# A change to a kernel

A Trainium2 kernel in raw Bass. Each change is traced through the code before it is run; then its result is given, and at the end why.

## The inputs

From the reference program:

~~~python
D_MODEL = 1024
BATCH = 1
SEQ = 512
DEPTH = 1
CHUNK = 64
D_MIX = D_MODEL
N_GROUPS = 4
GROUP_W = D_MIX // N_GROUPS
HEAD_DIM = 64
FOX_HEADS = GROUP_W // HEAD_DIM
FOX_DH = HEAD_DIM
Q_BLOCK = 128
FOX_BIAS_INIT = 2.0
GDN_HEADS = GROUP_W // HEAD_DIM
GDN_DK = HEAD_DIM
GDN_DV = HEAD_DIM
GDN_CONV = 4
HG_HEADS = GROUP_W // HEAD_DIM
HG_DK = HEAD_DIM
HG_DV = HEAD_DIM
HG_KW = HG_HEADS * HG_DK
GLA_HEADS = GROUP_W // HEAD_DIM
GLA_DV = HEAD_DIM
GLA_DK = HEAD_DIM // 2
GLA_KW = GLA_HEADS * GLA_DK
GLA_RANK = 16
GLA_NORM = 16.0
LA_BLOCK = 16
D_FF = ((8 * D_MODEL // 3 + 255) // 256) * 256
FFN_CONV = 3
EPS = 1e-6
IN_SIZES = (
    3 * GROUP_W, FOX_HEADS,
    3 * GROUP_W, GDN_HEADS, GDN_HEADS, GROUP_W,
    HG_KW, HG_KW, GROUP_W, GROUP_W,
    2 * GLA_KW, GROUP_W, GLA_RANK, GROUP_W,
)
IN_COLS = sum(IN_SIZES)
DEPTH_2 = 2
N_CONV_LAYERS = DEPTH_2 // 2
N_MLA_LAYERS = DEPTH_2 - N_CONV_LAYERS
CONV_WIDTH = 3
V_HEAD_DIM = 128
N_HEADS = D_MODEL // V_HEAD_DIM
def setup_inputs(seed=0):
    out = dict(first_inputs(seed))
    for name, value in second_inputs(seed + 1).items():
        if name != "x":
            out[name + "_2"] = value
    return out
def setup_inputs(seed=0):
    import zlib
    import numpy as np
    out = dict(_drawn_inputs(seed))
    spreads = {}
    factors = {'fox_b_f': 17.342,
     'gla_b_gk': 4.251,
     'ffn_conv_b': 3.886,
     'conv_norm_g_2': 4.487,
     'conv_ffn_norm_g_2': 27.13,
     'kv_norm_g_2': 40.593,
     'kv_latent_norm_g_2': 47.072,
     'mla_norm_g_2': 41.852,
     'mla_q_norm_g_2': 41.572,
     'mla_ffn_norm_g_2': 39.276,
     'final_norm_g_2': 7.994}
    for name, (base, spread) in spreads.items():
        noise = np.random.default_rng([zlib.crc32(name.encode()), seed]).standard_normal(out[name].shape)
        drawn = base * np.exp(spread * noise) if base else spread * noise
        out[name] = jnp.asarray(drawn.astype(out[name].dtype))
    for name, factor in factors.items():
        out[name] = (out[name] * factor).astype(out[name].dtype)
    return out
~~~

## The kernel

This version passes the check below. Parts that the changes do not touch are left out, as marked.

~~~python
import numpy as np
import concourse.bass as bass
from concourse import mybir
from contextlib import ExitStack
F32 = mybir.dt.float32
F32R = mybir.dt.float32r
I32 = mybir.dt.int32
ALU = mybir.AluOpType
ACT = mybir.ActivationFunctionType
AX = mybir.AxisListType
P = 128
T = 512
D = 1024
KT = D // P
TT = T // P
DH = 64
FF = 2816
FT = FF // P
THIRDS = ((0, 8), (8, 7), (15, 7))
GC = 64
# ... lines 21 to 26 left out
UNIT = KT * P
RAW = 4
PARTS = 2
_LEVELS = [1, 2, 4, 8, 16, 32]
_COLS = {}
def _lay():
    at = 0
# ... lines 34 to 48 left out
        at, n = _COLS[name]
# ... lines 50 to 92 left out
FIRST = {}
# ... lines 94 to 120 left out
        for part in range(3):
# ... lines 122 to 129 left out
    for part in range(2):
# ... lines 131 to 140 left out
LOADED = []
# ... lines 142 to 145 left out
class Steps:
    def __init__(self, sems, known):
        self.sems, self.known = sems, known
        self.count = dict.fromkeys(sems, 0)
        self.at, self.banks, self.ring, self.last = {}, {}, 0, {}
    def step(self, engine, name):
        assert name not in self.at, name
        self.count[engine] += 1
        self.at[name] = (engine, self.count[engine])
        return self.sems[engine], 1
    def after(self, name):
        if self.known is None:
            return self.sems["dve"], 1
        engine, value = self.known.at[name]
        return self.sems[engine], value
# ... lines 161 to 164 left out
        before = self.last.get(b)
        self.last[b] = key
        return b, before
    def bank(self, key):
        return self.known.banks[key] if self.known else 0
TILE0, NORM0, PAIR0, GATED0, XPART0 = {}, {}, {}, {}, {}
_tiles = _pairs = _gates = 0
for _s in ["w_out", "ffn1_up", "ffn1_down", "conv_in", "conv_out", "ffn2_up", "ffn2_down", "w_o", "ffn3_up", "ffn3_down"]:
    TILE0[_s] = _tiles
    if _s == "conv_in" or _s.endswith("_up"):
        _n = KT if _s == "conv_in" else FT
        PAIR0[_s], GATED0[_s] = _pairs, _gates
        _tiles += (3 if _s == "conv_in" else 2) * _n
        _pairs += _n
        _gates += 0 if _s == "conv_in" else _n
    else:
        NORM0[_s] = KT * len(NORM0)
        _tiles += KT
# ... lines 183 to 188 stand in the diff
    with ctx:
        def sb(name, shape, dt=F32, c=ctx):
            return c.enter_context(nc.sbuf_tensor(name, shape, dt))
        def sem(name):
            return ctx.enter_context(nc.semaphore(name))
        xT = sb("xT", [P, KT, T])
        xhi = sb("xhi", [P, KT, T], F32R)
        xlo = sb("xlo", [P, KT, T], F32R)
        raw = sb("raw", [P, RAW, UNIT])
        whi = sb("whi", [P, PARTS, UNIT], F32R)
        wlo = sb("wlo", [P, PARTS, UNIT], F32R)
# ... lines 200 to 202 left out
        sq = sb("sq", [P, 2, T])
        ssq = sb("ssq", [P, T])
        rs = sb("rs", [P, T])
        xg = sb("xg", [P, 2, T])
        stat = sb("stat", [P, 4, 4])
        credit = sb("credit", [P, 112])
        ps = ctx.enter_context(nc.psum_tensor("ps", [P, 8, T], F32))
        NRING = 6
        def acc(tile):
            return ps[:, tile % 2, :]
        def ring(b):
            return ps[:, 2 + b, :]
        def C(name):
            at, n = _COLS[name]
            return cst[:, at:at + n]
        def par(name, k=0):
            return pcol[:, _ROWS[name][0] + k:_ROWS[name][0] + k + 1]
        def tile_of(buf, m):
            return buf[:, bass.ds(m, 1), :].rearrange("p o t -> p (o t)")
        S = Steps({e: sem(f"{e}_steps") for e in ("pe", "act", "dve", "pool")}, known)
        step, after = S.step, S.after
        unit_loaded = [sem(f"unit_loaded{i}") for i in range(RAW)]
        hi_split, lo_split, unit_used = sem("hi_split"), sem("lo_split"), sem("unit_used")
        acc_free = sem("acc_free")
        x_hi, x_lo, squared, summed = sem("x_hi"), sem("x_lo"), sem("squared"), sem("summed")
# ... lines 228 to 233 stand in the diff
        pos_loaded, stored = sem("pos_loaded"), sem("stored")
        v, a, g, t_ = nc.vector, nc.scalar, nc.gpsimd, nc.tensor
        def f32(ap):
            return ap.bitcast(F32)
        def pe_ring(pe, key):
            b, before = S.take_bank(key, NRING)
            if before is not None:
                pe.wait_ge(*after(f"{before} taken"))
            return ring(b)
        def full(eng, key):
            eng.wait_ge(*after(f"{key} full"))
            return ring(S.bank(key))
        def unit_view(buf, u):
            _, kt, n, _ = UNITS[u]
            return buf[:, u % (RAW if buf is raw else PARTS), 0:kt * n].rearrange("p (k c) -> p k c", c=n)
        def is_past(u, i, per):
            return u + (per * i if isinstance(i, int) else 0) >= len(UNITS)
        def in_loop(value, i, per):
            return value if i is None else value + per * i
        def load_unit(sp, u):
            name, kt, n, pieces = UNITS[u]
            if u >= RAW:
                sp.wait_ge(lo_split, u - RAW + 1)
            at = 0
            for r0, c0, m in pieces:
                dst = unit_view(raw, u)[:, :, at:at + m]
                src = A[name][r0:r0 + kt * P, c0:c0 + m].rearrange("(k p) c -> p k c", p=P)
                sp.dma_start(dst, src).then_inc(unit_loaded[u % RAW], 16)
                at += m
        def load_loop(sp, stage, n_units, per, col):
            with sp.Fori(0, n_units // per) as i:
                for j in range(per):
# ... lines 266 to 268 left out
                    sp.wait_ge(lo_split, u - RAW + 1 + per * i)
                    src = A[name][r0:r0 + kt * P, bass.ds(col(i, j), n)].rearrange("(k p) c -> p k c", p=P)
                    sp.dma_start(unit_view(raw, u), src).then_inc(unit_loaded[u % RAW], 16)
        def elements(u, i, per):
            units = [UNITS[u]] + ([UNITS[u + per]] if i is not None and u + per < len(UNITS) else [])
            return max(kt * n for _, kt, n, _ in units)
        def split_hi(act, u, i=None, per=0):
            if is_past(u, i, per):
                return
            n = elements(u, i, per)
            act.wait_ge(unit_loaded[u % RAW], in_loop(LOADED[u], i, 16 * per // RAW))
            if u >= PARTS:
                act.wait_ge(unit_used, in_loop(u - PARTS + 1, i, per))
            a.activation(whi[:, u % PARTS, 0:n], raw[:, u % RAW, 0:n], ACT.Copy).then_inc(hi_split, 1)
        def split_lo(dve, u, i=None, per=0, e=v):
            if is_past(u, i, per):
                return
            n = elements(u, i, per)
            dve.wait_ge(hi_split, in_loop(u + 1, i, per))
            e.tensor_tensor(wlo[:, u % PARTS, 0:n], raw[:, u % RAW, 0:n], f32(whi[:, u % PARTS, 0:n]),
                            ALU.subtract).then_inc(lo_split, 1)
        def passes(out, wh, wl, xh, xl, first, last):
            t_.matmul(out, wh, xh, start=first, stop=False)
# ... lines 292 to 305 stand in the diff
            if ks is None or ks[1] == kt:
                last.then_inc(*(step("pe", full) if full else (unit_used, 1)))
        def pe_sum(pe, name, n0):
            out = pe_ring(pe, f"{name} sum")
            pe.wait_ge(summed, n0 + KT + 2)
            t_.matmul(out, C("ones"), ssq[:, :], start=True, stop=True).then_inc(*step("pe", f"{name} sum full"))
        def act_rstd(act, name, width, out, columns=T, table=True):
            key = f"{name} sum"
            if table:
                a.preload_act_table_set("natural_log_exp_and_others")
            bank = full(act, key)[:, 0:columns]
            a.activation(out, bank, ACT.Ln, scale=1.0 / width, bias=C("eps")).then_inc(*step("act", f"{key} taken"))
            act.wait_ge(*after(f"{key} taken"))
            a.activation(out, out, ACT.Exp, scale=-0.5).then_inc(*step("act", f"{name} rstd"))
        def dve_scale(dve, name, tiles, src, gain, hi, lo, rstd, r, before=None, unit=None):
            def low(k):
                dve.wait_ge(*after(f"{name} hi{k}"))
                v.tensor_tensor(lo[:, k, :], xg[:, k % 2, :], f32(hi[:, k, :]),
                                ALU.subtract).then_inc(*step("dve", f"{name} lo{k}"))
            dve.wait_ge(*after(rstd))
            if before:
                dve.wait_ge(*after(before))
            for k in range(tiles):
                if k >= 2:
                    dve.wait_ge(*after(f"{name} lo{k - 2}"))
# ... lines 331 to 343 left out
        def act_gained(act, name, k):
            a.activation(tile_of(xT if name == "final_norm_g_2" else xhi, k), tile_of(xT, k), ACT.Copy,
                         scale=gain_of(name, k)).then_inc(x_hi, 1)
# ... lines 347 to 359 left out
        def parts_of(name):
            return lambda pe, k: pe.wait_ge(x_lo, XPART0[name] + k + 1)
# ... lines 362 to 370 left out
        def pe_residual(pe, stage, thirds, x, ready, order=None):
            per, np_, tiles = round_of(thirds)
            parts = THIRDS if thirds else ((0, KT),)
            n0 = TILE0[stage]
            regained = x[0] is xhi
            def body(i, last, begin=0):
                for j in range(begin, per):
                    m, part = divmod(j, np_)
                    reads = last and j == per - 1
                    if part == 0:
                        pe.wait_ge(acc_free, n0 + m + 1 + tiles * i)
                    product(pe, FIRST[stage] + j, m, i, per, x, parts[part][0], part == 0, part == np_ - 1,
                            ready if m == 0 else None, order=None if reads else order, reads=reads)
            if x[0] is c_hi:
                for m, ks in ((0, (0, KT - 1)), (1, (0, KT // 2)), (0, (KT - 1, KT)), (1, (KT // 2, KT))):
                    if ks[0] == 0:
                        pe.wait_ge(acc_free, n0 + m + 1)
                    product(pe, FIRST[stage] + m, m, x=x, ready=ready if m == 0 else None, ks=ks)
                body(0, False, 2)
            with pe.Fori(x[0] is c_hi, KT // tiles - regained) as i:
                body(i, False)
            if regained:
                body(KT // tiles - 1, True)
        def act_residual(act, stage, thirds, gain, following=None):
            per, np_, tiles = round_of(thirds)
# ... lines 396 to 418 left out
        def dve_residual(dve, stage, thirds, gain, following=None):
# ... lines 420 to 463 left out
        def pe_up(pe, stage, name, gain, residual):
            n0 = TILE0[stage]
            def body(i, first):
                for j in range(4):
                    pe.wait_ge(acc_free, n0 + j + 1 + 4 * i)
                    product(pe, FIRST[stage] + j, j, i, 4, ready=parts_of(gain) if first and j == 0 else None)
                    if first and j == 0:
                        pe_sum(pe, name, NORM0[residual])
            body(0, True)
            with pe.Fori(1, FT // 2) as i:
                body(i, False)
        def act_up(act, stage, conv, h_hi, zS, yg, yu):
            u0, p0, n0 = FIRST[stage], PAIR0[stage], TILE0[stage]
            a.preload_act_table_set("silu_and_others")
            with act.Fori(0, FT // 2) as i:
                for j in range(4):
                    pair, is_up = j // 2, j % 2
                    m = pair + 2 * i
                    split_hi(act, u0 + j + 2, i, 4)
                    if conv:
                        mt = m + FT * is_up
                        act.wait_ge(prod_done, p0 + pair + 1 + 2 * i)
                        act.wait_ge(acc_free, n0 + j + 3 + 4 * i)
                        a.activation((yu if is_up else yg)[:, pair, :], zS[:, is_up, :], ACT.Identity,
                                     scale=ffn_w(2, mt), bias=ffn_b(mt)).then_inc(tap_done, 1)
                        if is_up:
                            act.wait_ge(conv_done, j + 2 + 4 * i)
                            a.activation(yg[:, pair, :], yg[:, pair, :], ACT.Silu).then_inc(gated, 1)
                    elif not is_up:
                        act.wait_ge(acc_free, n0 + j + 3 + 4 * i)
                        a.activation(yg[:, pair, :], zS[:, 0, :], ACT.Silu).then_inc(gated, 1)
                    if is_up:
                        act.wait_ge(prod_done, p0 + pair + 3 + 2 * i)
                        a.activation(tile_of(h_hi, m), xg[:, pair, :], ACT.Copy).then_inc(prod_hi, 1)
        def dve_up(dve, stage, conv, rstd, zS, yg, yu):
            u0, p0, n0 = FIRST[stage], PAIR0[stage], TILE0[stage]
            dve.wait_ge(*after(rstd))
            with dve.Fori(0, FT // 2) as i:
                for j in range(4):
                    pair, is_up = j // 2, j % 2
                    z = zS[:, is_up, :]
                    dve.wait_ge(unit_used, u0 + j + 1 + 4 * i)
                    if conv:
                        dve.wait_ge(conv_done, j + 1 + 4 * i)
                    else:
                        dve.wait_ge(prod_done, p0 + pair + 2 + 2 * i)
                    v.tensor_tensor(z, acc(j), rs[:, :], ALU.mult).then_inc(acc_free, 1)
                    split_lo(dve, u0 + j + 2, i, 4)
                    dve.wait_ge(acc_free, n0 + j + 3 + 4 * i)
                    if conv:
                        y, mt = (yu if is_up else yg)[:, pair, :], pair + 2 * i + FT * is_up
                        dve.wait_ge(tap_done, j + 1 + 4 * i)
                        v.scalar_tensor_tensor(y[:, 1:T], z[:, 0:T - 1], ffn_w(1, mt), y[:, 1:T], ALU.mult,
                                               ALU.add).then_inc(tap2_done, 1)
                        dve.wait_ge(tap2_done, j + 1 + 4 * i)
                        v.scalar_tensor_tensor(y[:, 2:T], z[:, 0:T - 2], ffn_w(0, mt), y[:, 2:T], ALU.mult,
                                               ALU.add).then_inc(conv_done, 1)
                    if is_up:
                        if conv:
                            dve.wait_ge(conv_done, j + 3 + 4 * i)
                        dve.wait_ge(gated, GATED0[stage] + pair + 1 + 2 * i)
# ... lines 525 to 530 stand in the diff
                for m in range(2):
                    pool.wait_ge(prod_hi, p0 + m + 1 + 2 * i)
                    g.tensor_tensor(tile_of(h_lo, m + 2 * i), xg[:, m, :], f32(tile_of(h_hi, m + 2 * i)),
                                    ALU.subtract).then_inc(prod_lo, 1)
        def pe_conv_in(pe):
            n0 = TILE0["conv_in"]
            def body(i, first):
                for j in range(12):
                    pe.wait_ge(acc_free, n0 + j + 1 + 12 * i)
                    product(pe, FIRST["conv_in"] + j, j, i, 12,
                            ready=parts_of("conv_norm_g_2") if first and j == 0 else None)
                    if first and j == 0:
                        pe_sum(pe, "conv norm", NORM0["ffn1_down"])
            body(0, True)
            with pe.Fori(1, KT // 4) as i:
                body(i, False)
        def act_conv_in(act, h_hi, zS, yS):
            u0, p0 = FIRST["conv_in"], PAIR0["conv_in"]
            with act.Fori(0, KT // 4) as i:
                for j in range(12):
                    m, part = divmod(j, 3)
                    split_hi(act, u0 + j + 2, i, 12)
                    if part == 2:
                        act.wait_ge(acc_free, TILE0["conv_in"] + j + 3 + 12 * i)
                        act.wait_ge(prod_done, p0 + m + 1 + 4 * i)
                        a.activation(yS[:, m % 2, :], zS[:, m % 2, :], ACT.Copy,
                                     scale=gain_of("conv_w_2", 2 * KT + m + 4 * i)).then_inc(tap_done, 1)
                        act.wait_ge(prod_done, p0 + m + 3 + 4 * i)
                        a.activation(tile_of(h_hi, m + 4 * i), xg[:, m % 2, :], ACT.Copy).then_inc(prod_hi, 1)
        def dve_conv_in(dve, bS, cS, zS, yS, r2):
            u0, p0, n0 = FIRST["conv_in"], PAIR0["conv_in"], TILE0["conv_in"]
            dve.wait_ge(*after("conv norm rstd"))
            v.tensor_tensor(r2[:, :], rs[:, :], rs[:, :], ALU.mult).then_inc(*step("dve", "conv norm rstd^2"))
            dve.wait_ge(*after("conv norm rstd^2"))
            with dve.Fori(0, KT // 4) as i:
                for j in range(12):
                    m, part = divmod(j, 3)
# ... lines 568 to 580 left out
                    c0 = 2 * FT + 2 * m + 8 * i
# ... lines 582 to 712 left out
        def pe_in(pe, u, ks=None):
# ... lines 714 to 721 left out
        def act_copy_in(act, u, dst, scale=1.0):
# ... lines 723 to 738 left out
        def dve_silu(dve, name, x, scale=1.0):
# ... lines 740 to 744 left out
        def act_head_norm(act, name, src, ready, scale, n=0):
# ... lines 746 to 767 left out
        def dve_head_norm(dve, name, src, gain, which=None):
# ... lines 769 to 894 left out
        HALF_T = T // 2
# ... lines 896 to 1181 left out
        def pe_la(pe, nm, also, unit):
            L = LA[nm]
# ... lines 1184 to 1278 left out
        def dve_la_setup(dve, nm):
            L = LA[nm]
# ... lines 1281 to 1301 left out
        def dve_la(dve, nm, also):
            L = LA[nm]
# ... lines 1304 to 1454 left out
        def attn_pe(pe, tag, heads, logits, values, PT, ready, between=None):
# ... lines 1456 to 1483 left out
        def attn_act(act, tag, heads, PT, each=None, start=None, behind=None):
# ... lines 1485 to 1513 left out
        def attn_dve(dve, tag, heads, each, between=None, behind=None):
# ... lines 1515 to 1559 left out
        def pe_fox(pe):
            def ready(pe, h):
# ... lines 1562 to 1600 left out
        def dve_fox(dve):
# ... lines 1602 to 1610 left out
            def gate(m):
# ... lines 1612 to 1614 left out
            for i in range(2):
                dve.wait_ge(*after(f"fox out rs{i}"))
# ... lines 1617 to 1626 left out
        def act_mix(act, tiles):
            for m in tiles:
                act.wait_ge(*after(f"mix{m}"))
                a.activation(xhi[:, m, :], mixT[:, m, :], ACT.Copy).then_inc(*step("act", f"mix hi{m}"))
        def dve_mix(dve, tiles):
            for m in tiles:
                dve.wait_ge(*after(f"mix hi{m}"))
                v.tensor_tensor(xlo[:, m, :], mixT[:, m, :], f32(xhi[:, m, :]),
                                ALU.subtract).then_inc(*step("dve", f"mix lo{m}"))
        mixers.close()
        ffn = ctx.enter_context(ExitStack())
        h_hi = sb("h_hi", [P, FT, T], F32R, ffn)
# ... lines 1639 to 1644 stand in the diff
        bS, cS, vS, yS = (sb(n, [P, 2, T], F32, conv) for n in ("bS", "cS", "vS", "yS"))
        r2 = sb("r2", [P, T], c=conv)
        conv.close()
        mla = ctx.enter_context(ExitStack())
        kn = sb("kn", [P, NH2, T], c=mla)
# ... lines 1650 to 1654 left out
        latent = ctx.enter_context(ExitStack())
# ... lines 1656 to 1661 left out
        ang, wrap = sb("ang", [P, 2, T], c=latent), sb("wrap", [P, T], c=latent)
        turns = sb("turns", [P, T], I32, latent)
        latent.close()
        attn = ctx.enter_context(ExitStack())
        PB["mla"] = sb("mla_P", [P, 4, T], c=attn)
# ... lines 1667 to 1677 stand in the diff
        for _g in range(2):
            MLA_TILES += [f"qp{2 * _g + p}" for p in range(2)] + [f"qn{4 * _g + h}" for h in range(4)]
        tile_no = {n: i for i, n in enumerate(MLA_TILES)}
        def mla_acc(name):
            return acc(tile_no[name])
# ... lines 1683 to 1685 left out
        def pe_latent_sum(pe, name, n):
            out = pe_ring(pe, f"{name} sum")
# ... lines 1688 to 1691 left out
        def act_latent_square(act, name, x, k, ready):
            act.wait_ge(*after(ready))
            a.activation(squares[name][:, k, :], x[:, k, :], ACT.Square).then_inc(*step("act", f"{name} square{k}"))
        def pe_mla(pe):
# ... lines 1696 to 1712 left out
            for h in range(NH2):
                pe_mla_wait(pe, f"kn{h}")
                product(pe, u + h // 4, tile_no[f"kn{h}"], x=(lhi, llo),
                        ready=(lambda pe, k: pe.wait_ge(*after(f"lat lo{k}"))) if h == 0 else None,
                        cols=P * (h % 4), full=f"kn{h} full" if h % 4 < 3 else None)
                if h == 3:
                    pe_latent_sum(pe, "cq", 3)
            for gr in range(2):
                pe.wait_ge(lo_split, u + 2 + gr + 1)
                wh, wl = (unit_view(b, u + 2 + gr) for b in (whi, wlo))
# ... lines 1723 to 1730 left out
            for gr in range(2):
                for p in range(2):
                    name = f"qp{2 * gr + p}"
                    pe_mla_wait(pe, name)
                    product(pe, u + 3 * gr, tile_no[name], x=(chi, clo), cols=P * p, full=f"{name} full" if p == 0 else None,
                            ready=(lambda pe, k: pe.wait_ge(*after(f"cq lo{k}"))) if name == "qp0" else None)
# ... lines 1737 to 1748 left out
            def ready(pe, h):
# ... lines 1750 to 1912 left out
        HALF = D // 2
# ... lines 1914 to 1939 left out
        def act_final(act):
            act_rstd(act, "final norm", D, final_rstd, TT)
            act.wait_ge(*after("final norm rstd"))
            for half, t in HALVES:
                if t % 2 == 0:
                    a.activation(fin[:, t, half * HALF:(half + 1) * HALF], final_full(act, half, t), ACT.Copy,
                                 scale=stat[:, t, 0:1]).then_inc(*step("act", f"final{half}{t} taken"))
# ... lines 1947 to 1953 left out
        def sp_final(sp):
            for half, t in HALVES:
                sp.wait_ge(*after(f"final{half}{t} taken"))
                cols = slice(half * HALF, (half + 1) * HALF)
# ... lines 1958 to 1963 left out
        def _(sp):
# ... lines 1965 to 1969 left out
            def up(i, j):
# ... lines 1971 to 1989 left out
        def _(pool):
# ... lines 1991 to 2003 left out
            pool_fox(pool)
            pool_load_again(pool)
            pool_residual(pool, "w_out", "mix1")
            pool_products(pool, "ffn1_up", FT, h_hi, h_lo)
# ... lines 2008 to 2018 stand in the diff
            pe_load(pe)
            for u in range(12):
                pe_in(pe, u)
            pe.wait_ge(cst_loaded, 16)
# ... lines 2023 to 2057 left out
            pe_fox(pe)
            pe_residual(pe, "w_out", False, (xhi, xlo), lambda pe, k: pe.wait_ge(*after(f"mix lo{k}")), MIX_ORDER)
            pe_up(pe, "ffn1_up", "norm2", "norm2_g", "w_out")
            def products(stage):
                return lambda pe, k: pe.wait_ge(prod_lo, PAIR0[stage] + k + 3)
# ... lines 2063 to 2074 stand in the diff
            act.dma_start(cst[:, 0:NCONST0], cst_d[:, 0:NCONST0]).then_inc(cst0_loaded, 16)
            load_rows(act)
            act_load(act)
            act.wait_ge(cst_loaded, 16)
            for u in range(9):
# ... lines 2080 to 2086 left out
                split_hi(act, u + 2)
            def unit(u):
                dst = (mx[:, 6, :], mx[:, 7, :], mixT[:, 0, :], mixT[:, 1, :], mixT[:, 6, :], mixT[:, 7, :])[u - 9]
                act_copy_in(act, u, dst, 32 ** -0.5 if u == 9 else 1.0)
                split_hi(act, u + 2)
# ... lines 2092 to 2149 left out
            act_fox(act)
            act_residual(act, "w_out", False, None, "norm2_g")
            act_rstd(act, "norm2", D, rs[:, :])
            act_up(act, "ffn1_up", True, h_hi, zS, yg, yu)
            act_residual(act, "ffn1_down", True, "conv_norm_g_2")
# ... lines 2155 to 2167 stand in the diff
        def _(dve):
            dve_load(dve)
            dve.wait_ge(cst_loaded, 16)
            for u in range(9):
                if u <= 5:
# ... lines 2173 to 2179 left out
                split_lo(dve, u + 2)
            split_lo(dve, 11)
            dve_gates(dve)
            split_lo(dve, 12)
# ... lines 2184 to 2230 left out
            def in_hg1(j):
                if j == 0:
                    split_lo(dve, 28)
                elif j == 1:
                    dve_fox_norm(dve, range(2))
                elif j == 3:
                    dve_fox_norm(dve, range(2, 4))
                    split_lo(dve, 29)
# ... lines 2239 to 2243 left out
            split_lo(dve, 30)
            dve_fox(dve)
            dve_mix(dve, MIX_ORDER[6:])
            dve_residual(dve, "w_out", False, None, "norm2_g")
            dve_up(dve, "ffn1_up", True, "norm2 rstd", zS, yg, yu)
# ... lines 2249 to 2259 stand in the diff
_OUT = (1, T, D)
def _program(nc, arrays, known):
    aps = {n: nc.dram_tensor(f"in_{n}", a.shape, mybir.dt.from_np(a.dtype), kind="ExternalInput").ap()
           for n, a in arrays.items()}
# ... lines 2264 to 2293 left out
~~~

## The check

Each version is built for the chip and then run in the instruction-level simulator with its race detector on. The run must end, and the outputs must be finite and agree with the reference within bounds. A version can fail by a data race, a semaphore race, a deadlock, NaN or inf, wrong values, a read of memory that it has not written, or a refusal by the build. The simulator fills memory that was never written with NaN and refuses most reads of bytes that still belong to an earlier tile.

## Change 1, to the kernel above

~~~diff
--- before.py
+++ after.py
@@ -183,6 +183,11 @@
 for _s in ["norm2_g", "conv_norm_g_2", "conv_ffn_norm_g_2", "kv_norm_g_2", "mla_norm_g_2", "mla_ffn_norm_g_2",
            "final_norm_g_2"]:
     XPART0[_s] = KT * len(XPART0)
+HU, HT = UNIT // 2, T // 2
+SEVEN_END = FT // 2 - 1
+SEVENS = SEVEN_END - 1
+SEVEN0 = {"ffn2_up": 0, "ffn3_up": 1}
+X_SUMS = ("t1", "t2", "t3", "t4")
 XREAD0 = {_s: (KT - 1) * _n for _n, _s in enumerate(["norm2_g", "mla_norm_g_2", "mla_ffn_norm_g_2"])}
 def build(nc, A, cst_d, out_d, known):
     ctx = ExitStack()
@@ -228,6 +233,9 @@
         tap_done, tap2_done, conv_done, gated = sem("tap_done"), sem("tap2_done"), sem("conv_done"), sem("gated")
         prod_done, prod_hi, prod_lo = sem("prod_done"), sem("prod_hi"), sem("prod_lo")
         x_read = sem("x_read")
+        sums_made, sums_hi, sums_lo = sem("sums_made"), sem("sums_hi"), sem("sums_lo")
+        block_done, block_kept, block_added = sem("block_done"), sem("block_kept"), sem("block_added")
+        S.sems["acc_free"] = acc_free
         x_loaded = [sem(f"x_loaded{i}") for i in range(TT)]
         cst0_loaded, cst_loaded = sem("cst0_loaded"), sem("cst_loaded")
         rows_loaded, small_loaded, x_again = sem("rows_loaded"), sem("small_loaded"), sem("x_again")
@@ -292,14 +300,14 @@
             t_.matmul(out, wh, xl, start=False, stop=False)
             return t_.matmul(out, wl, xh, start=False, stop=last)
         def product(pe, u, tile, i=None, per=0, x=(xhi, xlo), k0=0, start=True, stop=True, ready=None, cols=0,
-                    full=None, order=None, ks=None, reads=False):
+                    full=None, order=None, ks=None, reads=False, out=None):
             kt = UNITS[u][1]
             pe.wait_ge(lo_split, in_loop(u + 1, i, per))
             for n, k in list(enumerate(order or range(kt)))[slice(*(ks or (0, kt)))]:
                 if ready is not None:
                     ready(pe, k0 + k)
                 wh, wl = (unit_view(b, u)[:, k, cols:cols + P] for b in (whi, wlo))
-                last = passes(acc(tile), wh, wl, x[0][:, k0 + k, :], x[1][:, k0 + k, :],
+                last = passes(acc(tile) if out is None else out, wh, wl, x[0][:, k0 + k, :], x[1][:, k0 + k, :],
                               start and n == 0, stop and n == kt - 1)
                 if reads and n < kt - 1:
                     last.then_inc(x_read, 1)
@@ -525,6 +533,231 @@
                         dve.wait_ge(prod_lo, p0 + pair + 1 + 2 * i)
                         v.tensor_tensor(xg[:, pair, :], yg[:, pair, :], yu[:, pair, :] if conv else z,
                                         ALU.mult).then_inc(prod_done, 1)
+        def nth(stage, it, each):
+            return each * (SEVENS * SEVEN0[stage] + it - 1)
+        def w_part(buf, more, u, name):
+            g0, u0 = buf[:, u % PARTS, :], buf[:, (u + 1) % PARTS, :]
+            return {"g0": g0[:, 0:HU], "g1": g0[:, HU:UNIT], "s3": u0[:, 0:HU], "u1": u0[:, HU:UNIT],
+                    "s1": more[:, 0, :], "s2": more[:, 1, :], "s4": more[:, 2, :]}[name]
+        def x_part(name):
+            if name in X_SUMS:
+                n = X_SUMS.index(name)
+                return [b[:, n, :, :] for b in (t_hi, t_lo)]
+            k0, c0 = {"x11": (0, 0), "x21": (4, 0), "x22": (4, HT)}[name]
+            return [b[:, k0:k0 + 4, c0:c0 + HT] for b in (xhi, xlo)]
+        def seven_bank(stage, n):
+            b, at = {"m1": (0, 0), "m6": (1, 0), "m2": (1, HT), "m5": (2, 0), "m3": (3, 0), "m7": (4, 0), "m4": (5, 0)}[n]
+            return ring(S.bank(f"{stage} bank{b}"))[:, at:at + HT]
+        def pair_bank(stage, odd, j):
+            return ring(S.bank(f"{stage} bank{j}")) if odd else acc(j)
+        def pe_pair(pe, stage, u, i, odd, ready=None, also=None):
+            n0 = TILE0[stage]
+            for j in range(2):
+                if i is not None or u:
+                    pe.wait_ge(acc_free, in_loop(n0 + u, i, 4))
+                else:
+                    pe.wait_ge(acc_free, n0 + j + 1)
+                product(pe, FIRST[stage] + u + j, j, i, 4, ready=None if j else ready,
+                        out=pair_bank(stage, odd, j))
+                if also and j == 0:
+                    also()
+        def pe_seven(pe, stage, it):
+            u, n0 = FIRST[stage] + 2, TILE0[stage]
+            def multiply(n, w, x):
+                (xh, xl), wh, wl = x_part(x), w_part(whi, w_hi, u, w), w_part(wlo, w_lo, u, w)
+                for k in range(4):
+                    cols = slice(k * P, (k + 1) * P)
+                    last = passes(seven_bank(stage, n), wh[:, cols], wl[:, cols], xh[:, k, :], xl[:, k, :],
+                                  k == 0, k == 3)
+                return last
+            pe.wait_ge(acc_free, n0 + 2 + 4 * it)
+            pe.wait_ge(sums_lo, nth(stage, it, 2) + 2)
+            multiply("m1", "g0", "x11").then_inc(block_done, 1)
+            multiply("m6", "s2", "t2")
+            multiply("m5", "s1", "t1").then_inc(block_done, 1)
+            multiply("m2", "g1", "x21").then_inc(unit_used, 1)
+            pe.wait_ge(lo_split, u + 4 * it + 1)
+            multiply("m3", "s4", "x22").then_inc(block_done, 1)
+            pe.wait_ge(lo_split, u + 4 * it + 2)
+            multiply("m7", "s3", "t3").then_inc(block_done, 1)
+            multiply("m4", "u1", "t4").then_inc(unit_used, 1)
+        def pe_up_seven(pe, stage, name, gain, residual):
+            n0 = TILE0[stage]
+            pe_pair(pe, stage, 0, None, False, parts_of(gain), lambda: pe_sum(pe, name, NORM0[residual]))
+            for n in range(NRING):
+                pe_ring(pe, f"{stage} bank{n}")
+                S.at[f"{stage} bank{n} taken"] = ("acc_free", n0 + 2 * FT + 2)
+            pe_pair(pe, stage, 2, None, True)
+            for n in X_SUMS:
+                pe.wait_ge(*after(f"{stage} {n} lo"))
+            with pe.Fori(1, SEVEN_END) as it:
+                pe_pair(pe, stage, 0, it, False)
+                pe_seven(pe, stage, it)
+            for odd in range(2):
+                pe_pair(pe, stage, 4 * SEVEN_END + 2 * odd, None, odd)
+        def act_x_sums(act, stage, gain):
+            act.wait_ge(unit_used, FIRST[stage])
+            act.wait_ge(acc_free, TILE0[stage] + 2)
+            for k in range(4):
+                last = a.activation(tf["t3"][:, k, :], xT[:, k, HT:T], ACT.Copy, scale=par(gain, k))
+            last.then_inc(*step("act", f"{stage} x12"))
+            act.wait_ge(*after(f"{stage} d1"))
+            for k in range(4):
+                last = a.activation(tf["t1"][:, k, :], tf["t1"][:, k, :], ACT.Copy, scale=par(gain, k))
+            last.then_inc(*step("act", f"{stage} t1"))
+        def act_x_sums_hi(act, stage, names):
+            for n in names:
+                act.wait_ge(*after(f"{stage} {n}"))
+                a.activation(t_hi[:, X_SUMS.index(n), :, :], tf[n], ACT.Copy).then_inc(*step("act", f"{stage} {n} hi"))
+        def dve_x_sums(dve, stage, gain):
+            dve.wait_ge(unit_used, FIRST[stage])
+            dve.wait_ge(acc_free, TILE0[stage] + 2)
+            v.tensor_tensor(tf["t1"], xT[:, 0:4, HT:T], xT[:, 0:4, 0:HT],
+                            ALU.subtract).then_inc(*step("dve", f"{stage} d1"))
+            for name, c0, less, ready in (("t3", HT, "t3", "x12"), ("t2", HT, "t1", "t1"), ("t4", 0, "t2", "t2")):
+                dve.wait_ge(*after(f"{stage} {ready}"))
+                for k in range(4):
+                    last = v.scalar_tensor_tensor(tf[name][:, k, :], xT[:, 4 + k, c0:c0 + HT], par(gain, 4 + k),
+                                                  tf[less][:, k, :], ALU.mult, ALU.subtract)
+                last.then_inc(*step("dve", f"{stage} {name}"))
+        def dve_x_sum_lo(dve, stage, n):
+            dve.wait_ge(*after(f"{stage} {n} hi"))
+            at = X_SUMS.index(n)
+            v.tensor_tensor(t_lo[:, at, :, :], tf[n], f32(t_hi[:, at, :, :]),
+                            ALU.subtract).then_inc(*step("dve", f"{stage} {n} lo"))
+        def act_silu_gate(act, stage, u, i, odd, zS, yg):
+            act.wait_ge(acc_free, in_loop(TILE0[stage] + u + 3, i, 4))
+            a.activation(yg[:, odd, :], zS[:, 0, :], ACT.Silu).then_inc(gated, 1)
+        def act_seven(act, stage, it, zS, yg):
+            u, n0 = FIRST[stage] + 2, TILE0[stage]
+            split_hi(act, u - 1, it, 4)
+            act.wait_ge(sums_made, nth(stage, it, 4) + 2)
+            a.activation(w_hi[:, 0:2, :], xg[:, :, :], ACT.Copy).then_inc(sums_hi, 1)
+            split_hi(act, u, it, 4)
+            act_silu_gate(act, stage, 0, it, 0, zS, yg)
+            act.wait_ge(sums_made, nth(stage, it, 4) + 4)
+            a.activation(w_hi[:, 2, :], raw[:, u % RAW, HU:UNIT], ACT.Copy).then_inc(sums_hi, 1)
+            split_hi(act, u + 1, it, 4)
+            act.wait_ge(block_done, nth(stage, it, 4) + 1)
+            a.activation(kept["m1"], seven_bank(stage, "m1"), ACT.Copy).then_inc(block_kept, 1)
+            split_hi(act, u + 2, it, 4)
+            act_silu_gate(act, stage, 2, it, 1, zS, yg)
+        def act_up_seven(act, stage, h, h_hi, zS, yg):
+            u0 = FIRST[stage]
+            a.preload_act_table_set("silu_and_others")
+            for j in range(4):
+                if j < 3:
+                    split_hi(act, u0 + j + 2)
+                if j % 2 == 0:
+                    act_silu_gate(act, stage, j, None, j // 2, zS, yg)
+                if j == 0:
+                    act_x_sums_hi(act, stage, ("t4",))
+            with act.Fori(1, SEVEN_END) as it:
+                act_seven(act, stage, it, zS, yg)
+            u = 4 * SEVEN_END
+            split_hi(act, u0 + u + 1)
+            for j, tiles in enumerate((range(0, 6), range(6, 12), range(12, 17), range(17, 21))):
+                for m in tiles:
+                    act_product_hi(act, stage, m, h, h_hi)
+                split_hi(act, u0 + u + j + 2)
+                if j % 2 == 0:
+                    act_silu_gate(act, stage, u + j, None, j // 2, zS, yg)
+            act_product_hi(act, stage, FT - 1, h, h_hi)
+        def act_product_hi(act, stage, m, h, h_hi):
+            act.wait_ge(prod_done, PAIR0[stage] + m + 3)
+            a.activation(h_hi[:, m, :], h[:, m, :], ACT.Copy).then_inc(prod_hi, 1)
+        def pool_products_late(pool, stage, h, h_hi, h_lo):
+            for m in range(FT):
+                pool.wait_ge(prod_hi, PAIR0[stage] + m + 1)
+                g.tensor_tensor(h_lo[:, m, :], h[:, m, :], f32(h_hi[:, m, :]), ALU.subtract).then_inc(prod_lo, 1)
+        def dve_w_sums(dve, stage, it):
+            u = FIRST[stage] + 2
+            gate, up = raw[:, u % RAW, :], raw[:, (u + 1) % RAW, :]
+            for n in range(2):
+                dve.wait_ge(unit_loaded[(u + n) % RAW], in_loop(LOADED[u + n], it, 64 // RAW))
+            v.tensor_tensor(xg[:, 0, :], up[:, 0:HU], up[:, HU:UNIT], ALU.add).then_inc(sums_made, 1)
+            dve.wait_ge(sums_made, nth(stage, it, 4) + 1)
+            v.tensor_tensor(xg[:, 1, :], xg[:, 0, :], gate[:, 0:HU], ALU.subtract).then_inc(sums_made, 1)
+            v.tensor_tensor(up[:, 0:HU], gate[:, 0:HU], up[:, 0:HU], ALU.subtract).then_inc(sums_made, 1)
+            dve.wait_ge(sums_hi, nth(stage, it, 2) + 1)
+            v.tensor_tensor(w_lo[:, 0:2, :], xg[:, :, :], f32(w_hi[:, 0:2, :]), ALU.subtract).then_inc(sums_lo, 1)
+        def dve_gate_lo(dve, stage, it):
+            u = FIRST[stage] + 2
+            part = raw[:, u % RAW, HU:UNIT]
+            dve.wait_ge(hi_split, u + 4 * it + 1)
+            v.tensor_tensor(wlo[:, u % PARTS, :], raw[:, u % RAW, :], f32(whi[:, u % PARTS, :]),
+                            ALU.subtract).then_inc(sums_lo, 1)
+            dve.wait_ge(sums_lo, nth(stage, it, 2) + 2)
+            v.tensor_tensor(part, part, xg[:, 1, :], ALU.subtract).then_inc(sums_made, 1)
+        def dve_last_sum_lo(dve, stage, it):
+            u = FIRST[stage] + 2
+            dve.wait_ge(sums_hi, nth(stage, it, 2) + 2)
+            v.tensor_tensor(w_lo[:, 2, :], raw[:, u % RAW, HU:UNIT], f32(w_hi[:, 2, :]),
+                            ALU.subtract).then_inc(lo_split, 1)
+        def dve_up_unit(dve, stage, u, i, j, odd, zS):
+            at = in_loop(PAIR0[stage] + u // 2 + 2, i, 2)
+            dve.wait_ge(unit_used, in_loop(FIRST[stage] + u + j + 1, i, 4))
+            dve.wait_ge(prod_done, at)
+            v.tensor_tensor(zS[:, j, :], pair_bank(stage, odd, j), rs[:, :], ALU.mult).then_inc(acc_free, 1)
+        def dve_product(dve, stage, u, i, odd, h, zS, yg):
+            dve.wait_ge(acc_free, in_loop(TILE0[stage] + u + 4, i, 4))
+            dve.wait_ge(gated, in_loop(GATED0[stage] + u // 2 + 1, i, 2))
+            v.tensor_tensor(tile_of(h, in_loop(u // 2, i, 2)), yg[:, odd, :], zS[:, 1, :],
+                            ALU.mult).then_inc(prod_done, 1)
+        def dve_seven(dve, stage, it, h, zS, yg):
+            u = FIRST[stage] + 2
+            d0, a0 = nth(stage, it, 4), nth(stage, it, 7)
+            split_lo(dve, u - 1, it, 4)
+            dve_w_sums(dve, stage, it)
+            dve_up_unit(dve, stage, 0, it, 0, 0, zS)
+            dve_gate_lo(dve, stage, it)
+            dve_last_sum_lo(dve, stage, it)
+            dve_up_unit(dve, stage, 0, it, 1, 0, zS)
+            dve_product(dve, stage, 0, it, 0, h, zS, yg)
+            split_lo(dve, u + 1, it, 4)
+            dve.wait_ge(block_kept, nth(stage, it, 1) + 1)
+            dve.wait_ge(unit_used, u + 4 * it + 1)
+            v.tensor_tensor(kept["u2"], seven_bank(stage, "m6"), kept["m1"], ALU.add).then_inc(block_added, 1)
+            v.tensor_tensor(zS[:, 0, 0:HT], seven_bank(stage, "m2"), kept["m1"], ALU.add).then_inc(block_added, 1)
+            dve.wait_ge(block_added, a0 + 1)
+            v.tensor_tensor(kept["u4"], seven_bank(stage, "m5"), kept["u2"], ALU.add).then_inc(block_added, 1)
+            split_lo(dve, u + 2, it, 4)
+            dve.wait_ge(block_done, d0 + 3)
+            dve.wait_ge(block_added, a0 + 3)
+            v.tensor_tensor(zS[:, 0, HT:T], seven_bank(stage, "m3"), kept["u4"], ALU.add).then_inc(block_added, 1)
+            dve.wait_ge(block_added, a0 + 4)
+            v.tensor_tensor(zS[:, 0, :], zS[:, 0, :], rs[:, :], ALU.mult).then_inc(acc_free, 1)
+            dve.wait_ge(block_done, d0 + 4)
+            v.tensor_tensor(kept["u3"], seven_bank(stage, "m7"), kept["u2"], ALU.add).then_inc(block_added, 1)
+            dve.wait_ge(block_added, a0 + 5)
+            v.tensor_tensor(zS[:, 1, HT:T], seven_bank(stage, "m5"), kept["u3"], ALU.add).then_inc(block_added, 1)
+            dve.wait_ge(unit_used, u + 4 * it + 2)
+            v.tensor_tensor(zS[:, 1, 0:HT], seven_bank(stage, "m4"), kept["u3"], ALU.add).then_inc(block_added, 1)
+            dve.wait_ge(block_added, a0 + 7)
+            v.tensor_tensor(zS[:, 1, :], zS[:, 1, :], rs[:, :], ALU.mult).then_inc(acc_free, 1)
+            dve_product(dve, stage, 2, it, 1, h, zS, yg)
+        def dve_up_seven(dve, stage, gain, rstd, h, zS, yg):
+            u0 = FIRST[stage]
+            dve_x_sums(dve, stage, gain)
+            dve.wait_ge(*after(rstd))
+            for n in range(4):
+                odd, j = divmod(n, 2)
+                dve_up_unit(dve, stage, 2 * odd, None, j, odd, zS)
+                if n < 3:
+                    split_lo(dve, u0 + n + 2)
+                dve_x_sum_lo(dve, stage, ("t1", "t3", "t2", "t4")[n])
+                if j:
+                    dve_product(dve, stage, 2 * odd, None, odd, h, zS, yg)
+            with dve.Fori(1, SEVEN_END) as it:
+                dve_seven(dve, stage, it, h, zS, yg)
+            u = 4 * SEVEN_END
+            split_lo(dve, u0 + u + 1)
+            for n in range(4):
+                odd, j = divmod(n, 2)
+                dve_up_unit(dve, stage, u + 2 * odd, None, j, odd, zS)
+                split_lo(dve, u0 + u + n + 2)
+                if j:
+                    dve_product(dve, stage, u + 2 * odd, None, odd, h, zS, yg)
         def pool_products(pool, stage, n, h_hi, h_lo):
             p0 = PAIR0[stage]
             with pool.Fori(0, n // 2) as i:
@@ -1639,6 +1872,15 @@
         h_lo = sb("h_lo", [P, FT, T], F32R, ffn)
         zS, yg, yu = (sb(n, [P, 2, T], F32, ffn) for n in ("zS", "yg", "yu"))
         ffn.close()
+        seven = ctx.enter_context(ExitStack())
+        h = sb("h", [P, FT, T], F32, seven)
+        t_hi, t_lo = (sb(n, [P, 4, 4, HT], F32R, seven) for n in ("t_hi", "t_lo"))
+        w_hi, w_lo = (sb(n, [P, 3, HU], F32R, seven) for n in ("w_hi", "w_lo"))
+        zS3, yg3 = (sb(n, [P, 2, T], F32, seven) for n in ("zS3", "yg3"))
+        seven.close()
+        tf = {n: h[:, FT - 8 + 2 * i:FT - 6 + 2 * i, :].rearrange("p a (b t) -> p (a b) t", t=HT)
+              for i, n in enumerate(X_SUMS)}
+        kept = {"m1": sq[:, 0, 0:HT], "u4": sq[:, 0, HT:T], "u2": sq[:, 1, 0:HT], "u3": sq[:, 1, HT:T]}
         conv = ctx.enter_context(ExitStack())
         c_hi = sb("c_hi", [P, KT, T], F32R, conv)
         c_lo = sb("c_lo", [P, KT, T], F32R, conv)
@@ -1667,11 +1909,6 @@
         mla_PT = sb("mla_PT", [P, 2, TT, T], c=attn)
         attn.close()
         mla.close()
-        ffn3 = ctx.enter_context(ExitStack())
-        h3_hi = sb("h3_hi", [P, FT, T], F32R, ffn3)
-        h3_lo = sb("h3_lo", [P, FT, T], F32R, ffn3)
-        zS3, yg3 = (sb(n, [P, 2, T], F32, ffn3) for n in ("zS3", "yg3"))
-        ffn3.close()
         fin = sb("fin", [P, TT, D])
         MLA_TILES = [f"dkv{i}" for i in range(3)] + [f"dq{i}" for i in range(3)] + [f"kn{h}" for h in range(NH2)]
         MLA_TILES += [f"v{g}{t}" for g in range(2) for t in range(TT)]
@@ -2008,11 +2245,11 @@
             pool_residual(pool, "ffn1_down", "norm2 sum full")
             pool_products(pool, "conv_in", KT, c_hi, c_lo)
             pool_residual(pool, "conv_out", "conv norm sum full")
-            pool_products(pool, "ffn2_up", FT, h_hi, h_lo)
+            pool_products_late(pool, "ffn2_up", h, h_lo, h_hi)
             pool_residual(pool, "ffn2_down", "ffn2 norm sum full")
             pool_mla(pool)
             pool_residual(pool, "w_o", "mla norm sum full")
-            pool_products(pool, "ffn3_up", FT, h3_hi, h3_lo)
+            pool_products_late(pool, "ffn3_up", h, h_lo, h_hi)
             pool_residual(pool, "ffn3_down", "ffn3 norm sum full")
         @block.tensor
         def _(pe):
@@ -2063,12 +2300,12 @@
             pe_residual(pe, "ffn1_down", True, (h_hi, h_lo), products("ffn1_up"))
             pe_conv_in(pe)
             pe_residual(pe, "conv_out", False, (c_hi, c_lo), products("conv_in"))
-            pe_up(pe, "ffn2_up", "ffn2 norm", "conv_ffn_norm_g_2", "conv_out")
-            pe_residual(pe, "ffn2_down", True, (h_hi, h_lo), products("ffn2_up"))
+            pe_up_seven(pe, "ffn2_up", "ffn2 norm", "conv_ffn_norm_g_2", "conv_out")
+            pe_residual(pe, "ffn2_down", True, (h_lo, h_hi), products("ffn2_up"))
             pe_mla(pe)
             pe_residual(pe, "w_o", False, (xhi, xlo), lambda pe, k: pe.wait_ge(*after(f"mla O{k} taken")))
-            pe_up(pe, "ffn3_up", "ffn3 norm", "mla_ffn_norm_g_2", "w_o")
-            pe_residual(pe, "ffn3_down", True, (h3_hi, h3_lo), products("ffn3_up"))
+            pe_up_seven(pe, "ffn3_up", "ffn3 norm", "mla_ffn_norm_g_2", "w_o")
+            pe_residual(pe, "ffn3_down", True, (h_lo, h_hi), products("ffn3_up"))
             pe_final(pe)
         @block.scalar
         def _(act):
@@ -2155,13 +2392,17 @@
             act_rstd(act, "conv norm", D, rs[:, :])
             act_conv_in(act, c_hi, vS, yS)
             act_residual(act, "conv_out", False, "conv_ffn_norm_g_2")
+            act_x_sums(act, "ffn2_up", "conv_ffn_norm_g_2")
+            act_x_sums_hi(act, "ffn2_up", ("t1", "t3", "t2"))
             act_rstd(act, "ffn2 norm", D, rs[:, :])
-            act_up(act, "ffn2_up", False, h_hi, zS, yg, yu)
+            act_up_seven(act, "ffn2_up", h, h_lo, zS3, yg3)
             act_residual(act, "ffn2_down", True, "kv_norm_g_2")
             act_mla(act)
             act_residual(act, "w_o", False, None, "mla_ffn_norm_g_2")
+            act_x_sums(act, "ffn3_up", "mla_ffn_norm_g_2")
+            act_x_sums_hi(act, "ffn3_up", ("t1", "t3", "t2"))
             act_rstd(act, "ffn3 norm", D, rs[:, :])
-            act_up(act, "ffn3_up", False, h3_hi, zS3, yg3, None)
+            act_up_seven(act, "ffn3_up", h, h_lo, zS3, yg3)
             act_residual(act, "ffn3_down", True, "final_norm_g_2")
             act_final(act)
         @block.vector
@@ -2249,11 +2490,11 @@
             dve_residual(dve, "ffn1_down", True, "conv_norm_g_2")
             dve_conv_in(dve, bS, cS, vS, yS, r2)
             dve_residual(dve, "conv_out", False, "conv_ffn_norm_g_2")
-            dve_up(dve, "ffn2_up", False, "ffn2 norm rstd", zS, yg, yu)
+            dve_up_seven(dve, "ffn2_up", "conv_ffn_norm_g_2", "ffn2 norm rstd", h, zS3, yg3)
             dve_residual(dve, "ffn2_down", True, "kv_norm_g_2")
             dve_mla(dve)
             dve_residual(dve, "w_o", False, None, "mla_ffn_norm_g_2")
-            dve_up(dve, "ffn3_up", False, "ffn3 norm rstd", zS3, yg3, None)
+            dve_up_seven(dve, "ffn3_up", "mla_ffn_norm_g_2", "ffn3 norm rstd", h, zS3, yg3)
             dve_residual(dve, "ffn3_down", True, None)
             dve_final(dve)
     return S
~~~

### Trace

1. Hunks in order.
 - Constants: HU=512, HT=256, SEVEN_END=10, SEVENS=9, `SEVEN0`, `X_SUMS`.
 - New semaphores `sums_*`, `block_*`; `S.sems["acc_free"]`.
 - `product` gains `out=None`.
 - New seven-product bodies on PE, ACT, DVE; late products on ACT and Pool. They use `xg`, `raw`, `whi/wlo`, `w_hi/w_lo`, `t_hi/t_lo`, `sq` (as `kept`), acc banks and six ring banks.
 - New stack `seven` over the `ffn` bytes; `h3_*` removed.
 - Call sites for ffn2_up and ffn3_up change; `h_lo` now holds hi and `h_hi` holds lo.

2. Algebra. With A11=g0, A12=g1, A21=u0, A22=u1: `xg[:,0]`=u0+u1=s1, `xg[:,1]`=s1-g0=s2, `up[0:HU]`=g0-u0=s3, and the gate's second half becomes g1-s2=s4. On x: t1=x12-x11, t2=x22-t1, t3=x22-x12, t4=x21-t2. Outputs: m1+m2; m3+m5+m6+m1; m4+m7+m6+m1 (t4 has the flipped sign, so plus is right); m5+m7+m6+m1. Expanding the last: the Winograd C22. `multiply` pairs each weight with the right x block. `act_x_sums` scales d1 by gains 0..3, and the DVE scales tiles 4..7. Values are right.

3. Unit accounting. The peel splits u0+2..u0+4, with u0, u0+1 split by the prior stage. Trip `it` splits 4it+1, 4it+2 (its `lo_split` comes from `dve_last_sum_lo`), 4it+3, 4it+4. Trip 9 ends at unit 40. The tail splits 41, then 42..45; 44 and 45 are the next stage's first two. Both engines agree. `unit_used`: two from the pair, one on m2, one on m4: four per trip.

4. Is `raw` overwritten too early? The gate half is rewritten after `hi_split` u+4it+1 (ACT has read it) and after `sums_lo` +2 (DVE has read it). The up half is rewritten after `xg[:,0]` was made. ACT's `split_hi(u+1)` comes after its wait for `sums_made` +4, so it reads s3. The DMA reload waits `lo_split`, which for the gate follows ACT's s4 copy (`sums_hi` +2). Closed.

5. Reuse of `w_hi/w_lo`. ACT's `split_hi(u - 1, it, 4)` waits `unit_used` FIRST+4it, which is the m4 increment of the trip before, so PE has finished with w_hi. DVE's w_lo write waits ACT's `sums_hi`. `xg` is rewritten by DVE only after `sums_hi` +1 of the trip before and its own later reads. Closed.

6. `acc_free` runs two ahead: tile j read means n0+j+3 (from `act_up`'s wait). The pair at trip `it` waits n0+4it: tiles to 4it-3 read, the acc banks' last users. `pe_seven` waits n0+4it+2: tiles to 4it-1, so the previous ring set, or the peel's ring pair, is read. Tail: n0+40 covers tiles 36, 37; n0+42 covers 38, 39 in the ring. After 44 tiles the count is n0+46, the constant `n0 + 2 * FT + 2` put in `S.at`. Does `after` resolve it? `self.sems["acc_free"]` exists. Closed.

7. Bank 1 holds m6 and m2. m2's start clears bits of the whole bank. m6's group has ended by then; the Trainium skill's PSUM page says bits are cleared, not data, so m6 stays readable. DVE reads m6 only after `unit_used` u+4it+1, on m2's last matmul, so no engine pair meets in the bank. m5 is covered by the same wait; m3 by `block_done` +3, m7 by +4, m4 by `unit_used` +2. m1 is read by ACT after `block_done` +1, and DVE waits `block_kept`. Each DVE add has one PSUM input. Closed.

8. `block_added` order: u2=1, z0 low=2, u4=3, z0 high=4, u3=5, z1 high=6, z1 low=7. Waits +1, +3, +4, +5, +7 cover each read. The gate multiply waits +4, the up multiply +7. `zS3[:,0]` is rewritten after `dve_product` waited for `gated`, so Silu has read it. `yg3` is rewritten after an `acc_free` that follows the earlier product.

9. Cycle inside a trip? ACT: unit 4it+1, s1/s2, unit u (needs tile 4it's matmul, whose split is older), Silu, s4 (needs DVE `dve_gate_lo`, which needs `hi_split` of u, already issued), unit u+1, m1 copy, unit u+2, Silu. DVE needs from ACT and PE, in order, hi_split of unit 4it+1, sums_hi 1, tile 4it, hi_split u, sums_hi 2, tile 4it+1, gated, u+1, block_kept, m2, u+2, m3, m7, m4, and gated again. PE's m3 and m7 need `lo_split` u+4it+1 and +2, given before DVE waits for them. No cycle. Start: `act_x_sums` and `dve_x_sums` wait only for the previous stage and each other (x12, d1, t1); t4's hi comes after the first Silu and DVE takes t4's lo at n=3. PE's `pe_ring` needs the sum taken by ACT, which runs after t1, t3, t2. No cycle.

10. Overlay. Per partition, `h` is 45056 B over `h_hi`; t_hi, t_lo 16384 each and w_hi, w_lo 6144 each give 45056 over `h_lo`; then zS3, yg3. No growth past `ffn`. ACT writes `h_lo` tiles over t/w bytes: does PE still read them? The first such write follows `split_hi(u0 + 41)`, whose wait is `unit_used` u0+40, trip 9's m4. Closed. Pool writes `h_hi[m]` over `h[m]` elementwise, after `prod_hi`, so ACT has read h. PE waits `prod_lo` and takes (h_lo, h_hi) = (hi, lo). The argument swap is consistent in all three callers.

11. `tf` is h tiles 14..21. Product 14 is written at trip 7; tf's last readers, DVE t4 lo and ACT before it, are in the peel. Overlap with c_lo (t1 at 28672) is closed by `unit_used` >= FIRST, which covers conv_out. MLA bytes read by PE are covered likewise; the other MLA readers are left out.

12. `kept` over `sq`: `pe_sum` waits `summed` before any seven block, so old readers are done if `summed` counts those reads; its increments are left out. `xT` is read after `acc_free` >= n0+2; whether that increment sits on the xT update is in the left-out `dve_residual`. The count covers all eight tiles of the previous stage.

13. Tail products: ACT 0..20, then 21. Product 20 needs the Silu of j=0, issued earlier; 21 the Silu of j=2. `prod_done` p0+m+3 matches the old two-ahead offset. `nth` for ffn3 begins at each*9, matching nine trips in ffn2.

14. Weighing: no fault appears in the printed lines. The riskiest access is ACT writing hi parts into `h_lo` over t_hi/w_hi, closed by `split_hi(act, u0 + u + 1)`. The remaining doubt is in the left-out residual code. The forecast is a pass.

Verdict before the run: it passes the check (chance of passing: 82 in 100).

### Result

The version passed the check. It also gave the right result on a Trainium2 chip.

## Why change 1 passed

A near version deadlocked:

~~~text
DeadlockException: Deadlock detected!
simulate(): machine quiescent with 20 timeline(s) still parked — deadlock:
  core 0 I-1078: parked on SemWait { wait: SyncWait { sync_type: semaphore, id: 121, ant_name: Some("prod_hi"), wait_mode: sem_ge_imm, wait_value: Some(31), wait_reg: None }, receive_overhead_ns: 35 }
  core 0 I-12255: parked on SemWait { wait: SyncWait { sync_type: semaphore, id: 101, ant_name: Some("act_steps"), wait_mode: sem_ge_imm, wait_value: Some(281), wait_reg: None }, receive_overhead_ns: 11 }
[cut]
~~~

From that version to this one:

~~~diff
--- before.py
+++ after.py
@@ -584,8 +584,8 @@
         def pe_up_seven(pe, stage, name, gain, residual):
             n0 = TILE0[stage]
+            pe_pair(pe, stage, 0, None, False, parts_of(gain), lambda: pe_sum(pe, name, NORM0[residual]))
             for n in range(NRING):
                 pe_ring(pe, f"{stage} bank{n}")
                 S.at[f"{stage} bank{n} taken"] = ("acc_free", n0 + 2 * FT + 2)
-            pe_pair(pe, stage, 0, None, False, parts_of(gain), lambda: pe_sum(pe, name, NORM0[residual]))
             pe_pair(pe, stage, 2, None, True)
             for n in X_SUMS:
~~~

The riskiest place was the start of `pe_up_seven`. The deciding rule comes from the code: `pe_ring` waits for `{before} taken`, the release of whatever last held the bank, and each of the six stage banks is recorded as released only at `("acc_free", n0 + 2 * FT + 2)`, which is n0+46, after all 44 tiles.

Here `pe_pair(..., lambda: pe_sum(...))` runs first. The norm sum takes its bank while earlier keys own the ring. The later reservation that reuses that bank waits only for ACT's `Ln`, the `sum taken` step, which needs nothing further from PE.

The near version reserved all `NRING` = 6 banks first. The sum's `pe_ring` then met a reserved bank (the rotation in `take_bank` is left out, but every bank was held), so PE waited for `acc_free` n0+46 after issuing one tile. DVE waits for the rstd before reading that tile, so the count cannot arrive.

The message fits. `prod_hi` 31 is Pool's first product wait in ffn2_up: PAIR0 is 22 + 8 = 30, plus 1. `act_steps` 281 is likely DVE waiting for the rstd. PE's own wait is not among the uncut lines. The version also gave the right result on the chip.

The trace in hindsight. The forecast was right. Step 9 came nearest to the deciding point: `pe_ring` "needs the sum taken by ACT", so the reservation waits on a step that ACT can reach. It did not test the reverse dependence, the sum's own bank behind six reservations, which the near version shows to be the fatal one. Step 6 recounted n0+46 correctly but did not join it to `pe_sum`. Steps 11 and 12 rested on left-out lines: the other MLA readers, the increments of `summed`, and where `dve_residual` raises `acc_free`. The simulator pass settles these for the checker's run, and the correct chip result agrees.

To carry over. When a change reserves a whole ring of PSUM banks until a stage ends, check that every other user of the ring inside that stage takes its bank before the reservation, since its result may be needed to reach the release count.
